# A change to a kernel

A Trainium2 kernel in Tile. Each change is traced through the code before it is run; then its result is given, and at the end why.

## The inputs

From the reference program:

~~~python
D_MODEL = 1024
BATCH = 1
SEQ = 512
DEPTH = 1
CHUNK = 64
N_META = 16
META_PAD = CHUNK - N_META
Q_BLOCK = 128
FOX_HEADS = 8
FOX_HEAD_DIM = 64
FOX_WIDTH = FOX_HEADS * FOX_HEAD_DIM
GDN_HEADS = 8
GDN_HEAD_DIM = 64
GDN_WIDTH = GDN_HEADS * GDN_HEAD_DIM
GDN_CONV = 4
D_FF = 2816
FFN_CONV = 3
IN_SPLITS = (3 * FOX_WIDTH, FOX_HEADS, 3 * GDN_WIDTH, GDN_WIDTH, GDN_HEADS, GDN_HEADS, 2 * D_MODEL)
IN_WIDTH = 3 * FOX_WIDTH + FOX_HEADS + 4 * GDN_WIDTH + 2 * GDN_HEADS + 2 * D_MODEL
RMS_EPS = 1e-6
NEG_INF = -1e30
kernel_name = "hybrid_fox_gdn_convffn_meta"
_first_inputs = setup_inputs
_narrow_inputs = setup_inputs
~~~

The reference program's inputs, by name, type and shape:

~~~text
x: float32 [1, 512, 1024]
meta_tokens: float32 [16, 1024]
w_in: float32 [1, 1024, 5656]
fgt_bias: float32 [1, 8]
gdn_conv_w: float32 [1, 4, 1536]
gdn_a_log: float32 [1, 8]
gdn_dt_bias: float32 [1, 8]
gdn_norm_w: float32 [1, 64]
gate_bias: float32 [1, 2048]
w_branch_fox: float32 [1, 512, 1024]
w_branch_gdn: float32 [1, 512, 1024]
w_out: float32 [1, 1024, 1024]
norm_mix_w: float32 [1, 1024]
norm_ffn_w: float32 [1, 1024]
ffn_w_up: float32 [1, 1024, 5632]
ffn_conv_w: float32 [1, 3, 5632]
ffn_conv_b: float32 [1, 5632]
ffn_w_down: float32 [1, 2816, 1024]
norm_final_w: float32 [1024]
~~~

## The kernel

This version passes the check below. Parts that the changes do not touch are left out, as marked.

~~~python
import math
from contextlib import ExitStack, nullcontext
import numpy as np
import concourse.bass as bass
import concourse.tile as tile
from concourse import mybir
from concourse._compat import with_exitstack
from concourse.bass_isa import ReduceOp
from concourse.masks import make_identity
F32 = mybir.dt.float32
F32R = mybir.dt.float32r
I32 = mybir.dt.int32
# ... lines 13 to 17 left out
P = 128
D = 1024
KT = D // P
T = 528
NM = 16
OFF = 14
TO = T - OFF
# ... lines 25 to 27 left out
NCH = 9
C = 64
TP = NCH * C
EPS = 1e-6
GATES = list(range(8, 16)) + list(range(8))
TMPB = {'y': 2, 'cv': 2, 'th': 1, 'sq': 1}
SZB = 2
SOLVEP = 300
BF_A = 3
BFM = (0, 1, 3)
BPARTS = 1
INORDER = ()
W0K = 2
CC_AT = 1
N_WARM = 8
LAG = 0
X_AHEAD = 1
XPRIO = 1000
CSTQ = 1
# ... lines 47 to 53 stand in the diff
SOON_W = 200
SOON_E = 200
SOON_B = 100
F2B = 4
# ... lines 58 to 78 stand in the diff
        if dbg is not None:
            dbg(nc, name, ap)
    keep = ctx.enter_context(tc.tile_pool(name="keep", bufs=1))
    wraw = ctx.enter_context(tc.tile_pool(name="wraw", bufs=3))
    whi = ctx.enter_context(tc.tile_pool(name="whi", bufs=2))
    wlo = ctx.enter_context(tc.tile_pool(name="wlo", bufs=2))
    dram = ctx.enter_context(tc.tile_pool(name="dram", bufs=1, space=DRAM))
    mmp = ctx.enter_context(tc.tile_pool(name="mmp", bufs=3, space=PSUM))
    cst = keep.tile([P, C_N], F32, name="cst")
    prm = keep.tile([P, PG_N], F32, name="prm")
    ident = keep.tile([P, P], F32, name="ident")
    ones = keep.tile([P, P], F32, name="ones")
    epsb = keep.tile([P, 2], F32, name="epsb")
    dve.memset(ones, 1.0)
    dve.memset(epsb[:, 0:1], EPS)
    dve.memset(epsb[:, 1:2], 64.0 * EPS)
    make_identity(nc, ident)
    warm = mmp.tile([P, 512], F32, tag="mm", name="ps_warm")
    for i in range(N_WARM):
        pe.matmul(warm[:, 0:P], ident, ident, start=True, stop=True)
    def weights(src, k, name, eng=None, parts=1, cut=True):
        n = k * P
        raw = wraw.tile([P, 8 * P], F32, tag="raw", name=f"raw_{name}")
        hi = whi.tile([P, 8 * P], F32R, tag="hi", name=f"hi_{name}")
        lo = wlo.tile([P, 8 * P], F32R, tag="lo", name=f"lo_{name}")
        step = n // parts
# ... lines 105 to 107 left out
        with tc.high_priority(offset=SOON_W):
            for a in range(0, n, step):
                act.activation(hi[:, a:a + step], raw[:, a:a + step], AF.Copy)
                (eng or dve).tensor_tensor(lo[:, a:a + step], raw[:, a:a + step], hi[:, a:a + step].bitcast(F32), op=ALU.subtract)
        return hi, lo
    def product(ps, wh, wl, xh, xl, k0, k, a, b, first=True, last=True, w0=0):
        for i in range(k):
            ws = slice((w0 + i) * P, (w0 + i + 1) * P)
            pe.matmul(ps, wh[:, ws], xh[:, k0 + i, a:b], start=first and i == 0, stop=False)
            pe.matmul(ps, wh[:, ws], xl[:, k0 + i, a:b], start=False, stop=False)
            pe.matmul(ps, wl[:, ws], xh[:, k0 + i, a:b], start=False, stop=last and i == k - 1)
# ... lines 119 to 123 left out
    def norm_scale(pl, y, parts, n):
        v = pl.tile([P, n], F32, tag="nv", bufs=1, name="nv")
        t = pl.tile([P, n], F32, tag="nt", bufs=1, name="nt")
        for ps, a, b in parts:
            act.activation(y[:, a:b], ps, AF.Ln, scale=1.0 / D, bias=epsb[:, 0:1])
            dve.tensor_scalar(v[:, a:b], ps, 1.0 / D, EPS, op0=ALU.mult, op1=ALU.add)
        act.activation(y, y, AF.Exp, scale=-0.5)
        dve.tensor_tensor(t, y, y, op=ALU.mult)
        dve.scalar_tensor_tensor(t, t, -0.5, v, op0=ALU.mult, op1=ALU.mult)
        dve.scalar_tensor_tensor(y, t, 1.5, y, op0=ALU.add, op1=ALU.mult)
    ld = dram.tile([NCH, 4, P, C], F32, name="ld")
# ... lines 135 to 140 left out
    qd = dram.tile([12, P, T], F32, name="qd")
# ... lines 142 to 145 left out
    def bank(tag, name):
        return gps.tile([P, 512], F32, tag=tag, name=name, bufs=2 if tag == "a" else 3)
# ... lines 148 to 150 left out
    xh = projp.tile([P, KT, T], F32R, name="xh")
    xl = projp.tile([P, KT, T], F32R, name="xl")
    rstd = projp.tile([P, T], F32, name="rstd")
    rstdh = projp.tile([P, T], F32, name="rstdh")
    HALF = ((0, 264), (264, T))
    HALFO = ((OFF, OFF + 258), (OFF + 258, T))
    early = [(0, p) for p in range(4)] + [(1, g) for g in GATES[:N_EARLY]]
    early[X_AT:X_AT] = [(2, j) for j in range(3, 3 + N_FOX)]
    order, rest = list(range(9)), [(13, 17, 33)[kind] + i for kind, i in early]
    for step in PLAN.split():
# ... lines 161 to 166 left out
    for p in range(4):
        order += [33 + j for j in range(max(3 * p, 3 + N_FOX), 3 * p + 3)]
        order += [late_gates.pop(0) for _ in range(min(LATE[p], len(late_gates)))]
    order += late_gates
    ready, begun = {}, {}
    def w_in_tile(i):
        ready[i] = weights(w_in[i].rearrange("p k c -> p (k c)"), KT, f"in{i}", dve)
    def begin(i, halves, banks="mm"):
# ... lines 175 to 179 left out
        for h, (a, b) in enumerate(halves):
            tag = banks if isinstance(banks, str) else banks[h]
            ps = mmp.tile([P, 512], F32, tag="mm", name=f"ps_in{i}") if tag == "mm" else bank(tag, f"ps_in{i}")
# ... lines 183 to 194 left out
    with tc.tile_pool(name="inp", bufs=1) as inp:
        xr = inp.tile([P, KT, T], F32, name="xr")
        nc.scalar.dma_start(prm, par)
        w01, raw01 = [], []
        for i in range(2):
            raw01.append(wraw.tile([P, 8 * P], F32, tag="raw", name=f"raw_in{i}"))
            w01.append((inp.tile([P, 8 * P], F32R, name="hi_in0"), inp.tile([P, 8 * P], F32R, name="lo_in0")) if i == 0 else
                       (whi.tile([P, 8 * P], F32R, tag="hi", name="hi_in1"), wlo.tile([P, 8 * P], F32R, tag="lo", name="lo_in1")))
# ... lines 203 to 212 left out
        for k in range(KT):
            g = prm[:, PG_MIX + k:PG_MIX + k + 1]
            with tc.high_priority(offset=XPRIO):
                act.activation(xh[:, k, :], xr[:, k, :], AF.Copy, scale=g)
                if k in w01_at:
                    for i in range(2):
                        hi, lo = w01[i]
                        act.activation(hi[:, w01_at[k]], raw01[i][:, w01_at[k]], AF.Copy)
                dve.scalar_tensor_tensor(xl[:, k, :], xr[:, k, :], g, xh[:, k, :].bitcast(F32), op0=ALU.mult, op1=ALU.subtract)
                if k in w01_at:
                    for i in range(2):
                        hi, lo = w01[i]
# ... lines 225 to 240 left out
        parts = []
# ... lines 242 to 267 left out
        act.activation(gt, gt, AF.Tanh, bias=gbh[:, i:i + 1])
# ... lines 269 to 289 left out
    def fox_tiles(pl, pairs):
# ... lines 291 to 293 left out
        for h2 in range(2):
# ... lines 295 to 297 left out
        pool.tensor_copy(vh[:, :, 1, :], ones[:, 0:1].unsqueeze(2).broadcast_to([P, 5, C]))
# ... lines 299 to 304 left out
    def fox_q(p):
# ... lines 306 to 314 left out
        for h2 in range(2):
            r, q = slice(h2 * C, (h2 + 1) * C), slice((1 - h2) * C, (2 - h2) * C)
            act.activation(QH[r, h2, :], qf[r, 2:TO], AF.Copy)
            act.activation(QH[q, h2, :], qf[r, 2:TO], AF.Copy)
            dve.tensor_tensor(QL[r, h2, :], qf[r, 2:TO], QH[r, h2, :].bitcast(F32), op=ALU.subtract)
    def fox_k(p):
# ... lines 321 to 324 left out
        if 0 < p and 3 * p + 1 < 3 + N_FOX:
            nc.sync.dma_start(kf[:, 0:T], qd[3 * p + 1, :, 0:T])
# ... lines 327 to 329 left out
        for h2 in range(2):
            r, q = slice(h2 * C, (h2 + 1) * C), slice((1 - h2) * C, (2 - h2) * C)
            act.activation(KS[r, h2, 0:T], kf[r], AF.Copy)
            dve.tensor_tensor(KS[q, h2, 0:T], kf[r], KS[r, h2, 0:T].bitcast(F32), op=ALU.subtract)
    def fox_v(p):
        vf = fox.tmp(f"vf{p}")
        VH, VL = fox.vh[p], fox.vl[p]
        def evac(ps, a, b):
            dve.tensor_tensor(vf[:, a:b], ps, rstd[:, a:b], op=ALU.mult)
        if 0 < p and 3 * p + 2 < 3 + N_FOX:
            nc.sync.dma_start(vf[:, 0:T], qd[3 * p + 2, :, 0:T])
        else:
            project(35 + 3 * p, HALF, evac)
        pv = fox.bank("ps_fv")
        pw = fox.bank("ps_fw")
        for j in range(4):
            pe.transpose(pv[:, j * P:(j + 1) * P], vf[:, j * P:(j + 1) * P], ident)
        pe.transpose(pw[0:NM, 0:P], vf[:, SEQ:T], ident)
        act.activation(fox.vt[p], pv[0:NM, 0:P], AF.Copy)
        for ps, js, n in ((pv, slice(0, 4), P), (pw, slice(4, 5), NM)):
            src = ps[0:n, 0:(js.stop - js.start) * P].rearrange("p (j a c) -> p j a c", a=2, c=C)
            hi, lo = VH[0:n, js, 0:3:2, :], VL[0:n, js, 0:3:2, :]
            act.activation(hi, src, AF.Copy)
            dve.tensor_tensor(lo, src, hi.bitcast(F32), op=ALU.subtract)
    def fox_scores(p, h2):
# ... lines 355 to 357 left out
        for j, (c0, n, m0, dw, so, po) in enumerate(KTL):
            np_ = P if j < 4 else NM
            ps = fox.bank("ps_s")
            ks = slice(j * P, j * P + np_)
            pe.matmul(ps[0:np_, m0:], ks_[:, h2, ks], qh[:, h2, m0:], start=True, stop=False)
            pe.matmul(ps[0:np_, m0:], ks_[:, h2, ks], ql[:, h2, m0:], start=False, stop=True)
            nb = negc[0:np_, j, h:h + 1]
            mask = cst[0:np_, C_M0:C_M0 + dw] if j == 0 else cst[0:np_, C_M1:C_M1 + dw]
            dve.scalar_tensor_tensor(s[0:np_, so:so + dw], ps[0:np_, c0:c0 + dw], nb, mask,
                                     op0=ALU.add, op1=ALU.add)
            if n > dw:
                act.activation(s[0:np_, so + dw:so + n], ps[0:np_, c0 + dw:], AF.Identity, bias=nb)
            if j == 1:
                if MXC:
                    act.activation(mx[:, 0:c0], s[:, 0:c0], AF.Copy)
# ... lines 373 to 379 left out
        for j, (c0, n, m0, dw, so, po) in enumerate(KTL):
            np_ = P if j < 4 else NM
            dve.tensor_tensor(s[0:np_, so:so + n], s[0:np_, so:so + n], mb[0:np_, c0:], op=ALU.subtract)
        act.activation(s[:, 0:1328], s[:, 0:1328], AF.Exp, scale=0.5)
        act.activation(s[0:NM, 1328:], s[0:NM, 1328:], AF.Exp, scale=0.5)
        return s
    def fox_values(p, h2, s, den):
        VH, VL, PH, PL = fox.vh[p], fox.vl[p], PHb[h2], PLb[h2]
        r, q = slice(h2 * C, (h2 + 1) * C), slice((1 - h2) * C, (2 - h2) * C)
        for np_, a, b, po in ((P, 0, 1184, 0), (P, 1184, 1328, 1296), (NM, 1328, NS, 1440)):
            hi, lo = PH[0:np_, po:po + b - a], PL[0:np_, po:po + b - a]
            act.activation(hi, s[0:np_, a:b], AF.Copy)
            dve.tensor_tensor(lo, s[0:np_, a:b], hi.bitcast(F32), op=ALU.subtract)
        o = fps.tile([P, 512], F32, tag="o", bufs=2, name="ps_fo")
        vs = slice(h2, h2 + 2)
        for j, (c0, n, m0, dw, so, po) in enumerate(KTL):
            pr = slice(po - (c0 - m0), po + n)
            for t, (v, w) in enumerate(((VH, PH), (VH, PL), (VL, PH))):
                pe.matmul(o[:, m0:], v[:, j, vs, :].rearrange("p a c -> p (a c)"), w[:, pr],
                          start=j == 0 and t == 0, stop=j == 4 and t == 2)
        n = 1 if p < 3 else C
        act.activation(den[r.start:r.start + n], o[q.start:q.start + n], AF.Copy)
        act.activation(ofT[r, p, 2:], o[r], AF.Copy)
    with ExitStack() as gctx:
        gp = gctx.enter_context(tc.tile_pool(name="gp", bufs=1))
        subp = proj_ctx.enter_context(tc.tile_pool(name="sp", bufs=1, side="right"))
        ep_ctx = ExitStack()
        ep = ep_ctx.enter_context(tc.tile_pool(name="ep", bufs=1, side="right"))
        def tmp(tag, name):
            return ep.tile([P, T], F32, tag=tag, name=name, bufs=TMPB[tag])
        def main(ap):
            return ap.rearrange("p (n c) -> p n c", c=C)
        hmE = ep.tile([104, P], F32R, name="hmE")
        pool.memset(hmE.bitcast(F32), 0.0)
        dve.tensor_copy(hmE[0:40].rearrange("p (a b) -> p a b", b=C),
# ... lines 415 to 423 stand in the diff
        R1, R2, KB, AB = [], [], [], ep.tile([104, 2, TP], F32R, name="AB")
        def chunk_constants():
            for i in range(2):
                r1 = ep.tile([104, 4, 2, C], F32R, name=f"r1_{i}")
                pool.tensor_tensor(r1, cst[0:104, C_R1:C_R1 + 128].rearrange("p (b c) -> p b c", b=2).unsqueeze(1).broadcast_to([104, 4, 2, C]),
                                   cst[0:104, C_PM:C_PM + 4].unsqueeze(2).unsqueeze(3).broadcast_to([104, 4, 2, C]), op=ALU.mult)
                R1.append(r1)
                r2 = ep.tile([104, 2, C], F32R, name=f"r2_{i}")
                pool.tensor_tensor(r2, cst[0:104, C_R2:C_R2 + C].unsqueeze(1).broadcast_to([104, 2, C]),
                                   cst[0:104, C_HM2:C_HM2 + 2].unsqueeze(2).broadcast_to([104, 2, C]), op=ALU.mult)
                R2.append(r2)
                kb = ep.tile([P, 4, P], F32, name=f"kb_{i}")
# ... lines 436 to 442 stand in the diff
        def evac_small(ps, a, b):
            t = VB.rearrange("p a b c -> p (a b c)")[:, 512 + a:512 + b]
            dve.tensor_tensor(t[0:72, :b - a], ps[0:72, :], rstd[0:72, a:b], op=ALU.mult)
            sc, bi = cst[0:72, C_SG:C_SG + 1], sbs
            if a == 0:
                act.activation(xs[:, 0:NM], t[0:72, 0:NM], AF.Identity, scale=sc, bias=bi)
                act.activation(xs[:, P:P + 248], t[0:72, NM:264], AF.Identity, scale=sc, bias=bi)
            else:
                act.activation(xs[:, P + 248:], t[0:72, :264], AF.Identity, scale=sc, bias=bi)
        project(0, HALF, evac_small)
        W = 5 * 24
        ps = bank("a", "ps_t")
        for j in range(5):
            pe.transpose(ps[:, j * 72:(j + 1) * 72], xs[:, j * P:(j + 1) * P], ident[0:72, 0:72])
        sx, sp, se, s2, sr = (og[:, 640 + i * W:640 + (i + 1) * W] for i in range(5))
        sx, sp = (t.rearrange("p (a b) -> p a b", b=24) for t in (sx, sp))
        for g in range(3):
            dve.tensor_copy(sx[:, :, g * 8:(g + 1) * 8],
                            ps[:, 0:360].rearrange("p (j g) -> p j g", g=72)[:, :, g * 32:g * 32 + 8])
        sxf = sx.rearrange("p a b -> p (a b)")
        act.activation(se, sxf, AF.Abs)
        act.activation(se, se, AF.Exp, scale=-1.0)
        dve.tensor_scalar(s2, se, 2.0, None, op0=ALU.add)
        dve.reciprocal(s2, s2)
        dve.tensor_tensor(se, se, s2, op=ALU.mult)
        dve.tensor_tensor(s2, se, se, op=ALU.mult)
        dve.tensor_scalar(sr, s2, 1.0 / 17, None, op0=ALU.mult)
        for m in (15, 13, 11, 9, 7, 5, 3):
            dve.scalar_tensor_tensor(sr, sr, 1.0 / m, s2, op0=ALU.add, op1=ALU.mult)
        dve.tensor_scalar(s2, se, 2.0, None, op0=ALU.mult)
# ... lines 473 to 506 stand in the diff
        CUT = NM + 256
        def gdn_tile(kind, pair, ss=None):
            idx = kind * 4 + pair
            y = tmp("y", f"y{idx}")
            def evac(ps, a, b):
                dve.tensor_tensor(y[:, a:b], ps, rstdh[:, a:b], op=ALU.mult)
            project(1 + idx, HALF, evac)
            cw = prm[:, PG_GC + 4 * idx:PG_GC + 4 * idx + 4]
            a = tmp("cv", f"cv{idx}")
            act.activation(a, y[:, 0:T], AF.Copy, scale=cw[:, 3:4])
            for j in range(1, 4):
                dve.scalar_tensor_tensor(a[:, j:], y[:, 0:T - j], cw[:, 3 - j:4 - j], a[:, j:],
                                         op0=ALU.mult, op1=ALU.add)
            th = tmp("th", f"th{idx}")
            act.activation(th, a, AF.Tanh)
            if kind == 2:
                dve.scalar_tensor_tensor(a, th, 1.0, a, op0=ALU.add, op1=ALU.mult)
                return a
            d0, d1 = kq[:, pair, kind, 0, 0:NM], kq[:, pair, kind, 1:, :]
            dve.scalar_tensor_tensor(d0, th[:, 0:NM], 1.0, a[:, 0:NM], op0=ALU.add, op1=ALU.mult)
            dve.scalar_tensor_tensor(d1, main(th[:, NM:]), 1.0, main(a[:, NM:]), op0=ALU.add, op1=ALU.mult)
            sq = tmp("sq", f"sq{idx}")
            sqh, sql = (subp.tile([P, 1024], F32R, tag=t, name=n)[:, 0:T] for t, n in (("LS", f"sqh{idx}"), ("X", f"sql{idx}")))
            for t in (sqh, sq):
                act.activation(t[:, 0:NM], d0, AF.Square)
                act.activation(main(t[:, NM:T]), d1, AF.Square)
            dve.tensor_tensor(sql, sq, sqh.bitcast(F32), op=ALU.subtract)
            sel = selR[:, pair * 8:pair * 8 + 8]
            for i, t in enumerate((sqh, sql)):
                first, last = pair == 0 and i == 0, pair == 3 and i == 1
                pe.matmul(ss[0][0:8, 0:CUT], sel, t[:, 0:CUT], start=first, stop=last)
# ... lines 538 to 544 stand in the diff
                    t0 = NM + i * P if w == P else 0
                    pe.transpose(pv[0:w, i * P:(i + 1) * P], v[:, t0:t0 + w], ident)
                for i in range(2 if w == P else 1):
                    ns, r, w2 = slice(1 + i, NCH, 2) if w == P else slice(0, 1), slice(i * C, i * C + min(w, C)), min(w, C)
# ... lines 549 to 596 stand in the diff
            r1, r2, kb = R1[n % 2], R2[n % 2], KB[n % 2]
            for p in range(4):
                act.activation(r1[0:40, p], AB[0:40, :, cols].bitcast(F32), AF.Copy, scale=cst[0:40, C_PM + p:C_PM + p + 1])
            for h2 in range(2):
                act.activation(r2[64:104, h2], AB[64:104, 0, cols].bitcast(F32), AF.Copy, scale=cst[64:104, C_HM2 + h2:C_HM2 + h2 + 1])
            for h2 in range(2):
                rows = slice(h2 * C, (h2 + 1) * C)
                act.activation(kb[rows, :, rows], kq[rows, :, 0, n, :], AF.Copy)
            r1f = r1.rearrange("p a b c -> p (a b c)")
            pd = bank("a", "ps_d")
            pe.matmul(pd, r2.rearrange("p a b -> p (a b)"), r1f, start=True, stop=True)
            dx = ep.tile([P, 512], F32, tag="dx", bufs=2, name="dx")
            act.activation(dx, pd, AF.Exp)
            pa = bank("b", "ps_e")
            pe.matmul(pa, hmE, r1f, start=True, stop=True)
            ex = ep.tile([P, 512], F32, tag="ex", bufs=2, name="ex")
            act.activation(ex, pa, AF.Exp)
            pk = bank("b", "ps_kk")
            for p in range(4):
                pe.matmul(pk[:, p * P:(p + 1) * P], kb[:, p, :], kq[:, p, :, n, :],
                          start=True, stop=True)
            dve.tensor_tensor(LA[:, n].rearrange("p a b c -> p (a b c)"), pk, dx, op=ALU.mult)
            if n % 2 == 0 and n < NCH - 1:
                pt = bank("a", "ps_kt")
                for p in range(4):
                    pe.transpose(pt[:, p * P:(p + 1) * P], kq[:, p, 0, n:n + 2, :].rearrange("p a b -> p (a b)"), ident)
# ... lines 623 to 630 stand in the diff
            dve.tensor_tensor(kqn, kqn, ex.rearrange("p (a b c) -> p a b c", a=4, b=2), op=ALU.mult)
        LA2 = LA.rearrange("p n q w c -> p (n q) w c")
        def solve(L, Y, m, sub):
            np_ = L.shape[0]
            pool.memset(Y, 0.0)
            pool.memset(Y.rearrange("p a b -> p (a b)")[:, 0::m + 1], 1.0)
            for j in range(m - 1):
                w = m - 1 - j
                t = sub()[0:np_, 0:(j + 1) * w].rearrange("p (a b) -> p a b", b=w)
                dve.tensor_tensor(t, L[:, j, j + 1:].unsqueeze(1).broadcast_to([np_, j + 1, w]),
                                  Y[:, 0:j + 1, j:j + 1].broadcast_to([np_, j + 1, w]), op=ALU.mult)
                dve.tensor_tensor(Y[:, 0:j + 1, j + 1:], Y[:, 0:j + 1, j + 1:], t, op=ALU.subtract)
        def solve_meta():
            L0, X0 = (subp.tile([P, 1024], F32, tag=t, name=n)[0:8, 0:256].rearrange("p (a b) -> p a b", b=16)
                      for t, n in (("LS", "L0"), ("X", "X0")))
# ... lines 646 to 649 left out
            for h2 in range(2):
                nc.sync.dma_start(LA[h2 * C:h2 * C + 16, 0, :, 0, 0:16],
                                  x0d[h2 * 4:h2 * 4 + 4].rearrange("m s c -> s m c"))
        TZ = gp.tile([P, 32, 32], F32, name="TZ")
        def solve_blocks(_):
            LS, X = (subp.tile([P, 1024], F32, tag=n, name=n).rearrange("p (a b) -> p a b", b=32) for n in ("LS", "X"))
# ... lines 656 to 658 left out
            with tc.high_priority(offset=SOLVEP):
                solve(LS, X, 32, lambda: subp.tile([P, 256], F32, tag="sub", name="sub"))
                act.activation(LS[0:C], X[0:C].rearrange("p s c -> p c s"), AF.Copy)
            nc.sync.dma_start(td, LS[0:C])
            nc.sync.dma_start(xd, X)
# ... lines 664 to 669 left out
        def join_blocks(g):
            ms = range(g * 16, g * 16 + 16)
            pz = bank("a", "ps_z3")
# ... lines 673 to 676 left out
            for r in range(0, P, C):
                act.activation(TZ[r + 32:r + C, ms.start:ms.stop], pz[r + 32:r + C].rearrange("p (a b) -> p a b", b=32),
                               AF.Copy, scale=-1.0)
            pz = bank("a", "ps_z4")
# ... lines 681 to 684 left out
            for r in range(0, P, C):
                act.activation(LA2[r:r + 32, 4 + ms.start:4 + ms.stop, 0, 32:],
                               pz[r:r + 32].rearrange("p (a b) -> p a b", b=32), AF.Copy)
        S = gp.tile([P, 4, C], F32, name="S")
        ssn_, rsn_, rsv_ = (gp.tile([P, 3, 3, 4], F32, name=n) for n in ("ssn", "rsn", "rsv"))
        rst_ = gp.tile([P, 3, 3, 4], F32, name="rst")
        ON = []
        def heads(ps, o, lhsT, rhs, pairs, start=True, stop=True):
            for p in pairs:
                for h2 in range(2):
                    rows = slice(h2 * C, (h2 + 1) * C)
                    pe.matmul(ps[rows, o + p * C:o + (p + 1) * C], lhsT(rows, p), rhs[rows, p, :],
                              start=start is True or start == p, stop=stop, skip_group_check=start is not True)
        def chunk_step(n):
            p1, p2 = bank("b", "ps_1"), bank("b", "ps_2")
            kt = KTn[n] if n < NCH - 1 else None
            vn = gp.tile([P, 4, C], F32, tag="vn", bufs=2, name="vn")
            scd = r = None
            if n:
                r = gp.tile([P, 4, C], F32, tag="r", bufs=2, name="r")
                if n < NCH - 1:
                    scd = gp.tile([P, 4, C], F32, tag="scd", bufs=2, name="scd")
                    dve.tensor_tensor(scd, S, cd[:, :, n:n + 1].broadcast_to([P, 4, C]), op=ALU.mult)
            with tc.high_priority(offset=URGENT):
                for g in range(0, 4, GRP):
                    pairs, ps, pc = range(g, g + GRP), slice(g, g + GRP), slice(g * C, (g + GRP) * C)
                    if n:
                        heads(p1, 0, lambda rows, p: kq[rows, p, 0, n, :], S, pairs)
                        dve.tensor_tensor(r[:, ps], VB[:, n, ps], p1[:, pc].rearrange("p (a b) -> p a b", b=C), op=ALU.subtract)
                    heads(p1, 256, lambda rows, p: LA[rows, n, p, 0, :], r if n else VB[:, 0], pairs)
                    if n:
                        heads(p2, 0, lambda rows, p: kq[rows, p, 1, n, :], S, pairs, start=0, stop=False)
                    act.activation(vn[:, ps].rearrange("p a b -> p (a b)"), p1[:, 256 + g * C:256 + (g + GRP) * C], AF.Copy)
                    if n < NCH - 1:
                        heads(p1, 0, lambda rows, p: kt[rows, p, :], vn, pairs)
                        src = p1[:, pc].rearrange("p (a b) -> p a b", b=C)
                        if n:
                            dve.tensor_tensor(S[:, ps], scd[:, ps], src, op=ALU.add)
                        else:
                            dve.tensor_copy(S[:, ps], src)
            heads(p2, 0, lambda rows, p: LA[rows, n, p, 1, :], vn, range(4), start=None if n else 0)
            o = gp.tile([P, 256], F32, tag="o", bufs=4, name="o")
            act.activation(o, p2[:, 0:256], AF.Copy)
            sq = gp.tile([P, 256], F32, tag="osq", name="osq")
            act.activation(sq, o, AF.Square)
            dve.tensor_reduce(ssn_[:, n // 3, n % 3, :], sq.rearrange("p (a b) -> p a b", b=C), axis=AX.X, op=ALU.add)
            ON.append(o)
        def chunk_norm(i):
            ssn, rsn, rsv, t = (t[:, i] for t in (ssn_, rsn_, rsv_, rst_))
            dve.tensor_scalar(rsv, ssn, 1.0 / C, EPS, op0=ALU.mult, op1=ALU.add)
            dve.tensor_scalar(t.bitcast(I32), rsv.bitcast(I32), 1, None, op0=ALU.logical_shift_right)
            dve.tensor_scalar(rsn.bitcast(I32), t.bitcast(I32), -1.0, float(0x5f3759df), op0=ALU.mult, op1=ALU.add)
            for _ in range(3):
                dve.tensor_tensor(t, rsn, rsn, op=ALU.mult)
                dve.scalar_tensor_tensor(t, t, -0.5, rsv, op0=ALU.mult, op1=ALU.mult)
                dve.scalar_tensor_tensor(rsn, t, 1.5, rsn, op0=ALU.add, op1=ALU.mult)
        def chunk_out(n):
            o = ON[n]
            o3 = o.rearrange("p (a b) -> p a b", b=C)
            dve.tensor_tensor(o3, o3, rsn_[:, n // 3, n % 3, :].unsqueeze(2).broadcast_to([P, 4, C]), op=ALU.mult)
            po = bank("a", "ps_o")
            for j in range(2):
                pe.transpose(po[:, j * P:(j + 1) * P], o[:, j * P:(j + 1) * P], ident)
            lo, w, first = (0, 2, OFF) if n == 0 else (2 + (n - 1) * C, C, 0)
            sz = gp.tile([P, 4, C], F32, tag="sz", bufs=SZB, name="sz")[:, :, 0:w]
            nc.sync.dma_start(sz, zd[:, :, lo:lo + w].rearrange("q p c -> p q c"))
            dve.scalar_tensor_tensor(ogT[:, :, lo:lo + w],
                                     po[:, 0:256].rearrange("p (a b) -> p a b", b=C)[:, :, first:first + w],
                                     prm[:, PG_NW:PG_NW + 1], sz, op0=ALU.mult, op1=ALU.mult)
# ... lines 754 to 793 left out
    with ExitStack() as fctx:
# ... lines 795 to 797 left out
        fps = fps_ctx.enter_context(tc.tile_pool(name="fps", bufs=1, space=PSUM, reuse_waits="tile"))
# ... lines 799 to 810 left out
        fox.pool, fox.bufs = fp, 2
        fox.tmp = lambda name: (fox.fx.tile([P, T], F32, tag="tmp", bufs=2, name=name) if name in FXT
                                else f2.tile([P, T], F32, tag="tmp", name=name))
        fox.bank = lambda name: fps.tile([P, 512], F32, tag="s", bufs=3, name=name)
# ... lines 815 to 818 left out
        for h2 in range(2):
# ... lines 820 to 896 left out
        dve.tensor_tensor(lo, src, hi.bitcast(F32), op=ALU.subtract)
# ... lines 898 to 912 left out
    for e in range(KT):
        wh, wl, w0 = branch_weights(w_bg, "bg", e)
# ... lines 915 to 924 left out
    h2 = late.tile([P, KT, TO], F32, name="h2")
# ... lines 926 to 928 left out
    with ExitStack() as bctx:
# ... lines 930 to 950 left out
        for e in range(KT):
            wh, wl, w0, pss = begun_bf.pop(e, None) or (*branch_weights(w_bf, "bf", e), None)
# ... lines 953 to 986 left out
        parts = []
        for a, b in HO:
            ps = mmp.tile([P, 512], F32, tag="mm", name="ps_n2")[:, :b - a]
            pe.matmul(ps, ones, acc[:, a:b], start=True, stop=True)
            parts.append((ps, a, b))
        with tc.high_priority():
            norm_scale(bp, rstd2, parts, TO)
        note("h2", h2.rearrange("p a b -> p (a b)"))
    rb_ctx.close()
    mix_ctx.close()
    with ExitStack() as uctx:
# ... lines 998 to 1003 left out
        def up_tile(i):
            wh, wl = weights(w_up[i].rearrange("p k c -> p (k c)"), KT, f"up{i}")
# ... lines 1006 to 1010 left out
            w = prm[:, PG_FC + 3 * i:PG_FC + 3 * i + 3]
            o = utmp(f"v{i}")[:, 0:SEQ]
            act.activation(o, y[:, 2:], AF.Identity, scale=w[:, 2:3], bias=prm[:, PG_FB + i:PG_FB + i + 1])
            dve.scalar_tensor_tensor(o, y[:, 1:TO - 1], w[:, 1:2], o, op0=ALU.mult, op1=ALU.add)
            dve.scalar_tensor_tensor(o, y[:, 0:SEQ], w[:, 0:1], o, op0=ALU.mult, op1=ALU.add)
            return o
        for f in range(FT):
# ... lines 1018 to 1022 left out
            if f == 0:
                note("act0", g)
        acc = ap.tile([P, SEQ], F32, name="acc3")
        rstd3 = ap.tile([P, SEQ], F32, name="rstd3")
        def down_weights(e, c):
            k0, kn = ((0, 8), (8, 8), (16, 6))[c]
            return k0, kn, weights(w_down[e, :, k0:k0 + kn].rearrange("p k c -> p (k c)"), kn, f"dn{e}_{c}")
        def residual(e, ps, a, b):
            h3 = h2[:, e, 2 + a:2 + b]
            dve.tensor_tensor(h3, h3, ps, op=ALU.add)
            if e == 0:
                act.activation(acc[:, a:b], h3, AF.Square)
            else:
                sq = utmp("sq3")[:, 0:b - a]
                act.activation(sq, h3, AF.Square)
                if e < KT - 1 or a == 0:
                    pool.tensor_tensor(acc[:, a:b], acc[:, a:b], sq, op=ALU.add)
            act.activation(h3, h3, AF.Copy, scale=prm[:, PG_FIN + e:PG_FIN + e + 1])
            return sq if e else None
        ln_exp_table()
        for e in range(KT - 1):
            ps = mmp.tile([P, 512], F32, tag="mm", name="ps_dn")
            for c in range(3):
                k0, kn, (wh, wl) = down_weights(e, c)
                product(ps, wh, wl, fh, fl, k0, kn, 0, SEQ, first=c == 0, last=c == 2)
            residual(e, ps, 0, SEQ)
        dw = {}
        def last_half(a, b, parts):
            for c, i, n in parts:
                if c not in dw or (a and c == 0):
                    dw[c] = down_weights(KT - 1, c)
                k0, kn, (wh, wl) = dw[c]
                first, last = (c, i) == (2 if a else 0, 0), (c, i + n) == ((0, 8) if a else (2, 6))
                product(ps[a], wh, wl, fh, fl, k0 + i, n, a, b, first=first, last=last, w0=i)
        def scaled(i, a, b):
            h3 = h2[:, 2 * i:2 * i + 2, 2 + a:2 + b]
            dve.tensor_tensor(h3, h3, rstd3[:, a:b].unsqueeze(1).broadcast_to([P, 2, b - a]), op=ALU.mult)
            (nc.sync if i % 2 else nc.scalar).dma_start(out[:, 2 * i:2 * i + 2, a:b], h3)
        ps = {a: mmp.tile([P, 512], F32, tag="mm", name="ps_dn")[:, 0:256] for a in (0, 256)}
# ... lines 1062 to 1065 left out
        with tc.high_priority():
            residual(KT - 1, ps[0], 0, 256)
            with behind(pe):
                pe.matmul(pn[0], ones, acc[:, 0:256], start=True, stop=True)
# ... lines 1070 to 1073 left out
        pe.matmul(pn[256], ones, acc[:, 256:SEQ], start=True, stop=False)
        last_half(256, SEQ, TAIL2)
        with tc.high_priority():
            sq = residual(KT - 1, ps[256], 256, SEQ)
            pe.matmul(pn[256], ones, sq, start=False, stop=True)
# ... lines 1079 to 1085 left out
def _tiles(w):
    k, n = w.shape
    return np.ascontiguousarray(w.reshape(k // P, P, n // P, P).transpose(2, 1, 0, 3))
def _twos(t):
    n, p, k, m = t.shape
    return np.ascontiguousarray(t.reshape(n // 2, 2, p, k, m).transpose(0, 2, 1, 3, 4).reshape(n // 2, p, 2 * k, m))
def _cols(v):
    return v.reshape(-1, P).T
def _constants():
    r = np.arange(P)
    live = (r % 32) < 8
    hm = (live[:, None] & ((r % 2)[:, None] == np.arange(2))).astype(np.float32)
    pm = (live[:, None] & (((r % 8) // 2)[:, None] == np.arange(4))).astype(np.float32)
    sg = np.where(r < 64, -1.0, 1.0).astype(np.float32)[:, None]
    sel = (np.arange(8)[None, None, :] == 2 * np.arange(4)[None, :, None] + (r // C)[:, None, None])
    s, c = (r % C)[:, None], np.arange(C)[None, :]
    rows = np.concatenate([np.arange(8, 32), np.arange(40, 64), np.arange(72, 88)])
    mask = np.zeros((P, 2, C))
    mask[rows] = np.stack([np.where(s[:C] < c, 0.0, NEG), np.where(s[:C] <= c, 0.0, NEG)], 1)
    pick = np.zeros((P, C))
    pick[rows] = np.eye(C)
    pm[rows], hm2 = 1.0, hm.copy()
    hm2[rows] = 1.0
    lhs, rhs = live & (r < C), live & (r >= C)
    r1, r2 = mask + rhs[:, None, None], pick + lhs[:, None]
    ab = np.where((r < 32)[:, None, None], mask, 0.0)
    ab[72:88, 0] = pick[72:88]
# ... lines 1113 to 1119 stand in the diff
    w = a["w_in"][0]
    small = np.zeros((D, P), np.float32)
    small[:, 0:8] = w[:, 1536:1544]
    small[:, 32:40] = w[:, 3592:3600]
    small[:, 64:72] = w[:, 3600:3608]
    q0 = 1544
    chan = np.arange(512).reshape(2, 2, 2, C).transpose(0, 2, 1, 3).reshape(-1)
    fox = [w[:, j * 512 + p * P:j * 512 + (p + 1) * P] for p in range(4) for j in range(3)]
    w_in = np.concatenate([small, w[:, q0 + 512:q0 + 1024], w[:, q0:q0 + 512], w[:, q0 + 1024:q0 + 1536],
                           w[:, 3080:3592][:, chan], w[:, 3608:5656]] + fox, 1)
    up = a["ffn_w_up"][0].reshape(D, 2, FT, P).transpose(0, 2, 1, 3).reshape(D, 2 * DFF)
    fc = a["ffn_conv_w"][0].reshape(3, 2, FT, P).transpose(3, 2, 1, 0).reshape(P, 2 * FT * 3)
    fb = a["ffn_conv_b"][0].reshape(2, FT, P).transpose(2, 1, 0).reshape(P, 2 * FT)
    gcw = a["gdn_conv_w"][0].reshape(4, 3, 4, P)[:, [1, 0, 2]].transpose(3, 1, 2, 0).reshape(P, 48)
# ... lines 1134 to 1141 stand in the diff
    return {
        "xT": np.ascontiguousarray(x.T.reshape(KT, P, T).transpose(1, 0, 2)),
        "w_in": _tiles(w_in),
        "w_bg": _twos(_tiles(a["w_branch_gdn"][0][chan])),
        "w_bf": _twos(_tiles(a["w_branch_fox"][0])),
        "w_out": _tiles(a["w_out"][0]),
# ... lines 1148 to 1156 stand in the diff
    nc = bacc.Bacc("TRN2", target_bir_lowering=False, num_devices=1)
    arrays = layout(inputs)
    args = [nc.dram_tensor(n, arrays[n].shape, F32, kind="ExternalInput").ap() for n in _INS]
    out = nc.dram_tensor("out", (P, KT, SEQ), F32, kind="ExternalOutput").ap()
    with tile.TileContext(nc, schedule_with_timeline_sim=True) as tc:
        hybrid_block(tc, *args, out)
    r = run_bass_kernel_spmd(nc, [arrays], core_ids=[0])
    got = r.results[0]["out"]
    return np.ascontiguousarray(got.transpose(2, 1, 0).reshape(1, SEQ, D))
~~~

## The check

Each version is built for the chip and then run in the instruction-level simulator with its race detector on. The run must end, and the outputs must be finite and agree with the reference within bounds. A version can fail by a data race, a semaphore race, a deadlock, NaN or inf, wrong values, a read of memory that it has not written, or a refusal by the build. The simulator fills memory that was never written with NaN and refuses most reads of bytes that still belong to an earlier tile. Tile gives a tile its slot at its first write; tiles of one tag take their slots in the order in which the code first writes them, while other ready work may be reordered; a deadlock over slots is found when the kernel is built.

## Change 1, to the kernel above

~~~diff
--- before.py
+++ after.py
@@ -47,7 +47,7 @@
 MXC = 1
 FQP = 200000
 FXT = ("qf2", "kf2")
-LATE = (0, 3, 3, 2)
+LATE = (1, 3, 2, 2)
 BEHIND = 0
 URGENT = 100000
 FOXP = 100000
@@ -58,21 +58,24 @@
 GRP = 4
 N_EARLY = 11
 N_FOX = 3
-X_AT = 4
+X_AT = 6
 TAIL1 = [(2, 0, 6), (1, 0, 2)]
 TAIL2 = [(1, 2, 6), (0, 0, 8)]
 TAIL_N = 1
-PLAN = "p0 m v0 p1 v1 v2 p2 p3 p4 p5 v3 p6 p7 p8 f t0 F F s0 f f q0 f u0 k0 f u1 w0 f s1 f f s2 s3 s4 s5 f a0 f f F f s6 a1 f s7 s8 f f"
+PLAN = "p0 m v0 p1 v1 v2 p2 p3 p4 p5 v3 p6 p7 p8 f t0 F F s0 f f f q0 f u0 k0 u1 w0 f s1 f f s2 s3 s4 s5 f a0 f f F F s6 a1 f s7 s8 f f"
 NEG = -1e30
 LN_EXP = "natural_log_exp_and_others"
-PG_MIX, PG_FFN, PG_FIN, PG_GB, PG_SB, PG_AL, PG_NW = 0, 8, 16, 24, 40, 41, 42
-PG_GC, PG_FC, PG_FB = 43, 91, 223
-PG_N = 267
+PG_MIX, PG_FFN, PG_FIN, PG_GB, PG_SB, PG_AL, PG_NW = 0, 8, 16, 24, 40, 41, 49
+PG_GC, PG_FC, PG_FB = 50, 98, 230
+PG_N = 274
 C_HM, C_PM, C_SG, C_SEL, C_M0, C_M1, C_HM2, C_R1, C_R2, C_AB = 0, 2, 6, 7, 39, 151, 279, 281, 409, 473
 C_N = 601
+AR = 104
+T_X = 6 * 128
+T_M = T_X + 5 * 2 * AR
 @with_exitstack
 def hybrid_block(ctx: ExitStack, tc: tile.TileContext, xT, w_in, w_bg, w_bf, w_out, w_up, w_down,
-                 par, consts, out, dbg=None):
+                 par, consts, tabs, out, dbg=None):
     nc = tc.nc
     act, dve, pool, pe = nc.scalar, nc.vector, nc.gpsimd, nc.tensor
     def note(name, ap):
@@ -415,9 +418,8 @@
                         cst[0:40, C_HM:C_HM + 2].unsqueeze(2).broadcast_to([40, 2, C]))
         selR = ep.tile([P, 32], F32R, name="selR")
         pool.tensor_copy(selR, cst[:, C_SEL:C_SEL + 32])
-        nA = gp.tile([8, 1], F32, name="nA")
-        act.activation(nA, prm[0:8, PG_AL:PG_AL + 1], AF.Exp)
-        dve.tensor_scalar(nA, nA, -1.0, None, op0=ALU.mult)
+        eA = gp.tile([P, 8], F32, name="eA")
+        act.activation(eA, prm[:, PG_AL:PG_AL + 8], AF.Exp)
         sbs = gp.tile([72, 1], F32, name="sbs")
         dve.tensor_tensor(sbs, prm[0:72, PG_SB:PG_SB + 1], cst[0:72, C_SG:C_SG + 1], op=ALU.mult)
         VB = gp.tile([P, NCH, 4, C], F32, name="VB")
@@ -436,7 +438,7 @@
                 pool.memset(kb, 0.0)
                 KB.append(kb)
             for w in range(2):
-                pool.tensor_copy(main(AB[:, w]), cst[0:104, C_AB + w * C:C_AB + (w + 1) * C].unsqueeze(1).broadcast_to([104, NCH, C]))
+                pool.tensor_copy(AB[:, w, NM:C], cst[0:104, C_AB + w * C + NM:C_AB + (w + 1) * C])
         og = ogT.rearrange("p a b -> p (a b)")
         xs = og[0:72, 0:5 * P]
         pool.memset(xs[:, 0:P], 0.0)
@@ -473,34 +475,63 @@
         dve.scalar_tensor_tensor(sr, sr, 1.0, s2, op0=ALU.add, op1=ALU.mult)
         dve.scalar_tensor_tensor(sp.rearrange("p a b -> p (a b)"), sxf, 0.0, sr, op0=ALU.max, op1=ALU.add)
         LA = gp.tile([P, NCH, 4, 2, C], F32, name="LA")
-        rows = LA.rearrange("p a b c d -> p (a b c d)")
-        lf, lnb, g, smask, cs, c528, gc, lnk = (rows[0:8, i * TP:(i + 1) * TP] for i in range(8))
-        lnq = lf
-        psm = bank("a", "ps_m")
-        for gi, (row, sc) in enumerate(((lf, -1.0), (lnb, -1.0), (g, nA))):
-            pr = bank("a", "ps_r")
-            pe.transpose(psm[0:8, gi * P:(gi + 1) * P], sp[:, 0, gi * 8:(gi + 1) * 8], ident)
-            for j in range(4):
-                pe.transpose(pr[0:8, j * P:(j + 1) * P], sp[:, j + 1, gi * 8:(gi + 1) * 8], ident)
-            dve.tensor_scalar(row[:, 0:NM], psm[0:8, gi * P:gi * P + NM], sc, None, op0=ALU.mult)
-            dve.tensor_scalar(row[:, NM:C], psm[0:8, gi * P + NM:gi * P + C], 0.0, None, op0=ALU.mult)
-            dve.tensor_scalar(row[:, C:], pr[0:8, :], sc, None, op0=ALU.mult)
-        pool.memset(smask, 1.0)
-        dve.tensor_tensor_scan(cs, smask, lf, 0.0, op0=ALU.mult, op1=ALU.add)
-        dve.tensor_copy(c528[:, 0:NM], cs[:, 0:NM])
-        dve.tensor_copy(c528[:, NM:T], cs[:, C:])
-        pool.memset(main(smask)[:, :, 0:1], 0.0)
-        dve.tensor_tensor_scan(gc, smask, g, 0.0, op0=ALU.mult, op1=ALU.add)
+        LAf = LA.rearrange("p a b c d -> p (a b c d)")
+        tab = LAf[:, 2304:2304 + T_M + 1]
+        nc.sync.dma_start(tab, tabs)
+        within, later0, later1, upto, in0, in1 = (tab[:, i * P:(i + 1) * P] for i in range(6))
+        X = tab[:, T_X:T_M].rearrange("p (j w r) -> p j w r", w=2, r=AR)
+        dve.tensor_scalar(sp[:, 0], sp[:, 0], tab[:, T_M:T_M + 1], None, op0=ALU.mult)
+        sp0, sp1, sp2 = (sp[:, :, i * 8:(i + 1) * 8] for i in range(3))
+        at = 640 + 5 * W
+        g, gc, gb, gl, t0, t1 = (og[:, at + i * 40:at + (i + 1) * 40].rearrange("p (j h) -> p j h", h=8) for i in range(6))
+        before = og[:, at + 240:at + 272].rearrange("p (j h) -> p j h", h=8)
+        dve.scalar_tensor_tensor(g, sp2, -1.0, eA.unsqueeze(1).broadcast_to([P, 5, 8]), op0=ALU.mult, op1=ALU.mult)
+        dve.tensor_copy(before[:, 0], sp0[:, 0])
+        for j in range(1, 4):
+            dve.tensor_tensor(before[:, j], before[:, j - 1], sp0[:, j], op=ALU.add)
         negc = mixp.tile([P, 5, 8], F32, name="negc")
         ps = bank("a", "ps_c")
-        for j in range(5):
-            w = min(P, T - j * P)
-            pe.transpose(ps[0:w, j * 8:(j + 1) * 8], c528[:, j * P:j * P + w], ident[0:8, 0:8])
-        dve.tensor_scalar(negc[:, 0:4], ps[:, 0:32].rearrange("p (a b) -> p a b", b=8), -2.0, None, op0=ALU.mult)
-        dve.tensor_scalar(negc[0:16, 4], ps[0:16, 32:40], -2.0, None, op0=ALU.mult)
-        note("c528", c528[:, 0:T])
-        note("gc", gc)
-        note("lnb", lnb)
+        for k, (lhs, rhs, a, b) in enumerate(((later0, sp0[:, 1:5], 0, 4), (upto, sp0[:, 0:1], 0, 1),
+                                              (later1, sp0[:, 1:5], 1, 5), (ones, before, 1, 5))):
+            pe.matmul(ps[:, a * 8:b * 8], lhs, rhs, start=k == 0, stop=k == 3, skip_group_check=True)
+        act.activation(negc.rearrange("p a b -> p (a b)"), ps[:, 0:40], AF.Copy, scale=2.0)
+        ps = bank("a", "ps_g")
+        for k, lhs in enumerate((within, in0, in1)):
+            pe.matmul(ps[:, k * 40:(k + 1) * 40], lhs, g, start=True, stop=True)
+        act.activation(gc.rearrange("p a b -> p (a b)"), ps[:, 0:40], AF.Copy)
+        tot = ps[:, 40:120].rearrange("p (i j h) -> p i j h", i=2, h=8)
+        cd = gp.tile([P, 4, NCH], F32, name="cd")
+        for h2 in range(2):
+            r = slice(h2 * C, (h2 + 1) * C)
+            act.activation(cd[r, :, 0], tot[r, 0, 0, h2:8:2], AF.Exp)
+            for i in range(2):
+                act.activation(cd[r, :, 1 + i:NCH:2], tot[r, i, 1:5, h2:8:2].rearrange("p j a -> p a j"), AF.Exp)
+        for i in range(2):
+            r = slice(i * C, (i + 1) * C)
+            dve.tensor_tensor(gl[r], tot[r, i], gc[r], op=ALU.subtract)
+        dve.tensor_tensor(gb, gc, sp1, op=ALU.subtract)
+        tokf = gp.tile([P, 5, 2, 8], F32, name="tokf")
+        act.activation(tokf[:, :, 0, :], sp1, AF.Exp, scale=-1.0)
+        def token_log(kind, ss, sc):
+            row, bi = xs[0:8], epsb[0:8, kind:kind + 1]
+            act.activation(row[:, 0:NM], ss[0][0:8, 0:NM], AF.Ln, scale=sc, bias=bi)
+            act.activation(row[:, P:P + 256], ss[0][0:8, NM:CUT], AF.Ln, scale=sc, bias=bi)
+            act.activation(row[:, P + 256:], ss[1][0:8, 0:256], AF.Ln, scale=sc, bias=bi)
+            ps = bank("a", "ps_l")
+            for j in range(5):
+                pe.transpose(ps[:, j * 8:(j + 1) * 8], row[:, j * P:(j + 1) * P], ident[0:8, 0:8])
+            return ps[:, 0:40].rearrange("p (j h) -> p j h", h=8)
+        def to_rows(w, parts, n):
+            for t, c in parts:
+                hi = X[:, :, w, c:c + 8]
+                dve.tensor_copy(hi.bitcast(F32R), t)
+                dve.tensor_tensor(X[:, :, w, c + 32:c + 40].bitcast(F32R), t, hi, op=ALU.subtract)
+            ps, pm = bank("a", "ps_x"), bank("a", "ps_xm")
+            for j in range(1, 5):
+                pe.transpose(ps[0:n, (j - 1) * P:j * P], X[:, j, w, 0:n], ident)
+            pe.transpose(pm[0:n, 0:P], X[:, 0, w, 0:n], ident)
+            act.activation(AB[0:n, w, C:], ps[0:n, :], AF.Copy)
+            act.activation(AB[0:n, w, 0:NM], pm[0:n, 0:NM], AF.Copy)
         kq = gp.tile([P, 4, 2, NCH, C], F32, name="kq")
         pool.memset(kq[:, :, :, 0, NM:], 0.0)
         pool.memset(VB[:, 0], 0.0)
@@ -538,7 +569,6 @@
                 pe.matmul(ss[1][0:8, 0:256], sel, t[:, CUT:], start=first, stop=last)
         def v_tile(p):
             v = gdn_tile(2, p)
-            beta = tokf[:, :, 0, :].rearrange("p n (a b) -> p n a b", b=2)[:, :, p, :]
             for m, w in ((4, P), (1, NM)):
                 pv = bank("a", "ps_vt")
                 for i in range(m):
@@ -549,48 +579,29 @@
                     for h2 in range(2):
                         dve.tensor_tensor(VB[h2 * C:h2 * C + w2, ns, p, :],
                                           pv[r, 0:m * P].rearrange("p (n h c) -> p n h c", h=2, c=C)[:, :, h2, :],
-                                          beta[0:w2, ns, h2].unsqueeze(2).broadcast_to([w2, m, C]), op=ALU.mult)
+                                          tokf[r, 1:5, 0, 2 * p + h2].unsqueeze(2).broadcast_to([w2, m, C]) if w == P else
+                                          tokf[0:w2, 0:1, 0, 2 * p + h2].unsqueeze(2).broadcast_to([w2, m, C]), op=ALU.mult)
         if CC_AT < 0:
             with behind(pool):
                 chunk_constants()
-        for kind, row, sc in ((0, lnk, 1.0), (1, lnq, 64.0)):
+        for kind, sc in ((0, 1.0), (1, 64.0)):
             ss = [bank("b", "ps_ss"), bank("b", "ps_ss")]
             for pair in range(4):
                 gdn_tile(kind, pair, ss)
             if kind == CC_AT:
                 with behind(pool):
                     chunk_constants()
-            bi = epsb[0:8, kind:kind + 1]
-            act.activation(row[:, 0:C], ss[0][0:8, 0:C], AF.Ln, scale=sc, bias=bi)
-            act.activation(row[:, C:C + 256], ss[0][0:8, NM:CUT], AF.Ln, scale=sc, bias=bi)
-            act.activation(row[:, C + 256:], ss[1][0:8, 0:256], AF.Ln, scale=sc, bias=bi)
+            ln = token_log(kind, ss, sc)
+            if kind == 0:
+                dve.scalar_tensor_tensor(t0, ln, -0.5, gb, op0=ALU.mult, op1=ALU.add)
+                dve.scalar_tensor_tensor(t1, ln, -0.5, gc, op0=ALU.mult, op1=ALU.subtract)
+                dve.scalar_tensor_tensor(gl, ln, -0.5, gl, op0=ALU.mult, op1=ALU.add)
+                act.activation(tokf[:, :, 1, :], gl, AF.Exp)
+                to_rows(0, ((t0, 0), (t1, 64)), AR)
+            else:
+                dve.scalar_tensor_tensor(t0, ln, -0.5, gc, op0=ALU.mult, op1=ALU.add)
+                to_rows(1, ((t0, 0),), 40)
         note("kq", kq.rearrange("p a b c d -> p (a b c d)"))
-        ar, br, kl = [g, smask], cs, c528
-        bh = ep.tile([8, TP], F32R, tag="bh", bufs=1, name="bh")
-        dve.tensor_tensor(kl, gc, lnb, op=ALU.add)
-        dve.scalar_tensor_tensor(ar[0], lnk, -0.5, kl, op0=ALU.mult, op1=ALU.add)
-        dve.scalar_tensor_tensor(ar[1], lnq, -0.5, gc, op0=ALU.mult, op1=ALU.add)
-        dve.scalar_tensor_tensor(br, lnk, -0.5, gc, op0=ALU.mult, op1=ALU.subtract)
-        dve.tensor_tensor(main(kl), main(br), main(gc)[:, :, C - 1:C].broadcast_to([8, NCH, C]), op=ALU.add)
-        for w in range(2):
-            dve.tensor_copy(AB[0:8, w], ar[w])
-            dve.tensor_tensor(AB[32:40, w], ar[w], AB[0:8, w].bitcast(F32), op=ALU.subtract)
-        dve.tensor_copy(bh, br)
-        dve.tensor_copy(AB[64:72, 0], bh.bitcast(F32))
-        dve.tensor_tensor(AB[96:104, 0], br, bh.bitcast(F32), op=ALU.subtract)
-        tokf = gp.tile([C, NCH, 2, 8], F32, name="tokf")
-        ps = bank("a", "ps_f")
-        for n in range(NCH):
-            for w, row in enumerate((lnb, kl)):
-                pe.transpose(ps[0:C, (n * 2 + w) * 8:(n * 2 + w + 1) * 8], row[:, n * C:(n + 1) * C], ident[0:8, 0:8])
-        act.activation(tokf, ps[0:C, 0:144].rearrange("p (a b c) -> p a b c", a=NCH, b=2), AF.Exp)
-        cdr = gp.tile([8, 4, NCH], F32, name="cdr")
-        dve.tensor_tensor(cdr, main(gc)[:, :, C - 1].unsqueeze(1).broadcast_to([8, 4, NCH]),
-                          cst[0:8, C_PM:C_PM + 4].unsqueeze(2).broadcast_to([8, 4, NCH]), op=ALU.mult)
-        ps = bank("a", "ps_cd")
-        pe.matmul(ps[:, 0:36], hmE[0:8].bitcast(F32), cdr.rearrange("p a b -> p (a b)"), start=True, stop=True)
-        cd = gp.tile([P, 4, NCH], F32, name="cd")
-        act.activation(cd.rearrange("p a b -> p (a b)"), ps[:, 0:36], AF.Exp)
         KTn = []
         def chunk_pre(n):
             cols = slice(n * C, (n + 1) * C)
@@ -623,8 +634,9 @@
                 for i in range(2):
                     kt = gp.tile([P, 4, C], F32, tag="kt", bufs=NCH - 1, name="kt")
                     ptv = pt[i * C:(i + 1) * C].rearrange("p (a b c) -> p a b c", b=2, c=C)
+                    tr = slice(0, C) if n + i == 0 or (n + i) % 2 else slice(C, P)
                     for h2 in range(2):
-                        f = tokf[:, n + i, 1, :].rearrange("p (a b) -> p a b", b=2)[:, :, h2].unsqueeze(2).broadcast_to([C, 4, C])
+                        f = tokf[tr, (n + i + 1) // 2, 1, h2:8:2].unsqueeze(2).broadcast_to([C, 4, C])
                         dve.tensor_tensor(kt[h2 * C:(h2 + 1) * C], ptv[:, :, h2, :], f, op=ALU.mult)
                     KTn.append(kt)
             kqn = kq[:, :, :, n, :]
@@ -1113,7 +1125,11 @@
     m0 = np.where(r[:, None] <= np.arange(112)[None, :] + NM, 0.0, NEG)
     m1 = np.where(r[:, None] <= np.arange(128)[None, :], 0.0, NEG)
     parts = [hm, pm, sg, sel.reshape(P, 32), m0, m1, hm2, r1.reshape(P, 2 * C), r2, ab.reshape(P, 2 * C)]
-    return np.ascontiguousarray(np.concatenate([q.astype(np.float32) for q in parts], 1))
+    t, u = r[:, None], r[None, :]
+    sums = [(t <= u) & (t // C == u // C), t <= u - NM, t <= u + P - NM, t <= u, t + 0 * u < C, t + 0 * u >= C]
+    abt = np.tile(ab[:AR].transpose(2, 1, 0), (2, 1, 1))
+    tabs = [*sums, np.tile(abt[:, None], (1, 5, 1, 1)).reshape(P, -1), t < NM]
+    return [np.ascontiguousarray(np.concatenate([q.astype(np.float32) for q in p], 1)) for p in (parts, tabs)]
 def layout(inputs):
     a = {k: np.asarray(v) for k, v in inputs.items()}
     x = np.concatenate([a["meta_tokens"], a["x"][0]], 0)
@@ -1134,8 +1150,7 @@
     sb = np.zeros((P, 1), np.float32)
     sb[0:8, 0] = a["fgt_bias"][0]
     sb[64:72, 0] = a["gdn_dt_bias"][0]
-    al = np.zeros((P, 1), np.float32)
-    al[0:8, 0] = a["gdn_a_log"][0]
+    al = np.broadcast_to(a["gdn_a_log"][0], (P, 8))
     nw = np.concatenate([a["gdn_norm_w"][0]] * 2)[:, None]
     par = np.concatenate([_cols(a["norm_mix_w"][0]), _cols(a["norm_ffn_w"][0]), _cols(a["norm_final_w"]),
                           _cols(a["gate_bias"][0]), sb, al, nw, gcw, fc, fb], 1)
@@ -1148,9 +1163,10 @@
         "w_up": _tiles(up),
         "w_down": _tiles(a["ffn_w_down"][0]),
         "par": np.ascontiguousarray(par),
-        "consts": _constants(),
+        "consts": _constants()[0],
+        "tabs": _constants()[1],
     }
-_INS = ["xT", "w_in", "w_bg", "w_bf", "w_out", "w_up", "w_down", "par", "consts"]
+_INS = ["xT", "w_in", "w_bg", "w_bf", "w_out", "w_up", "w_down", "par", "consts", "tabs"]
 def kernel(**inputs):
     import concourse.bacc as bacc
     from concourse.bass_utils import run_bass_kernel_spmd
~~~

### Trace

1. The diff, in order.
 - `LATE`, `X_AT` and `PLAN` move the emission of early and late projection tiles.
 - `PG_*`: the A-log column becomes eight columns.
 - `AR`, `T_X`, `T_M`: offsets of a new input `tabs`.
 - `nA` [8,1] becomes `eA` [P,8].
 - The `AB` constant copy shrinks to columns NM:C.
 - The row-form scans are replaced by token-form sums: `tab` inside `LA`, scratch inside `og`, banks `ps_c`, `ps_g`, `ps_l`, `ps_x`, `ps_xm` of tag "a".
 - `v_tile` and `chunk_pre` index the new `tokf` [P,5,2,8].
 - `bh`, `cdr` and the old `tokf` go.
 - The host side builds `tabs` and the wider `al`.

2. Parameter offsets. 41+8=49, one column gives 50, 48 give 98, 132 give 230, 44 give 274. `par` concatenates sb, al (P,8), nw, gcw, fc, fb in that order. They agree.

3. `tabs` width. Six 128-column masks make 768 = `T_X`. `abt` is (C,2,104) tiled to (128,2,104), repeated five times: 1040 columns, so `T_M` = 1808, plus `t < NM`: 1809. The slice `LAf[:, 2304:4113]` fits in 9·512 = 4608. The argument order and `_INS` match. The DMA writes every byte of `tab` before the first read, `sp[:, 0]` times `tab[:, T_M]`.

4. Does anything overwrite `tab` early? It covers LA chunks 4 (second half) to 8. The printed LA writers are `chunk_pre`, `solve_meta` and `join_blocks`, all emitted after `to_rows(1, ...)`. Tile orders the overlapping accesses.

5. Scratch in `og`. `xs` is 0:640, the five softplus buffers are 640:1240, and `at` = 1240. Six slices of 40 end at 1480, `before` at 1512. `chunk_out` writes `ogT` columns up to 514 in four pairs, so the flat size is at least 2056. No overlap.

6. Forget-gate sum. For position 128j+u, tile j+1 contributes where t ≤ u−16: `later0` with `sp0[:,1:5]` into columns 0:32. Tile j contributes where t ≤ u+112: `later1` into 8:40. For j=0, tile 0 gives `upto`, masked past token 16. For j=1 the previous whole tile is `before[:,0]`; for j=4 `before[:,3]` holds tiles 0 to 3. This matches the old −2·cumsum of −softplus, now scale 2.0.

7. Accumulation bits in `ps_c`. k=0 starts and clears the bank, writing 0:32. k=1 adds on 0:8. k=2 adds on 8:32 and overwrites 32:40, whose bits are clear. k=3 adds on 8:40. As the Trainium skill's PSUM page states, a matmul without the first flag adds where the bit is set and overwrites elsewhere. Columns 0:8 never see `stop=True`, but that page gives `last_mm` no effect on the hardware, and `skip_group_check=True` is passed.

8. Chunk sums. `within` gives the cumulative sum inside 64 tokens; `in0` and `in1` give half totals on all 128 outputs. Each of the three matmuls in `ps_g` is a finished group on its own columns, so clearing bits leaves the data. `cd[r,:,1+i:9:2]` takes tile j, half i, which is chunk 1+2(j−1)+i: 1,3,5,7 and 2,4,6,8. Shapes are [64,4,4] both sides after the rearrange. Chunk 0 reads `tot[r,0,0,...]`, [64,4].

9. `gl` is total minus `gc` per half, then −0.5·ln; the old `kl` is the same. `gb` = gc − sp1 equals gc + lnb. t0 and t1 match `ar[0]`, `br`, and later `ar[1]`.

10. `token_log`. It writes xs columns 0:16, 128:384 and 384:640 on rows 0:8. Are 16:128 written? `pool.memset(xs[:, 0:P], 0.0)` wrote them and `evac_small` leaves them alone, so the transposes read zeros. The `ss` reads, 0:16, 16:272 and 0:256, lie inside the matmul outputs. Outputs are [128,8] with `ident[0:8,0:8]`.

11. `to_rows`. X holds masks from the DMA at rows 8:32 and picks at 72:88; hi/lo go to 0:8/32:40 and 64:72/96:104. The transposed tile gives `AB[0:104,0,C:]` and `AB[0:104,0,0:16]`; for w=1 only 0:40. `chunk_pre` reads rows 0:40 of both w and 64:104 of w=0. Columns 16:64 come from the pool copy in `chunk_constants`, emitted at kind 1 before any `chunk_pre`. It no longer touches the columns that kind 0 wrote, so the later copy destroys nothing. Writing `hi.bitcast(F32R)` rounds, and the subtraction keeps the remainder, as before.

12. Bank slots. `ps_l` is last read by the vector operations before `to_rows` makes `ps_x` and `ps_xm`. At most two "a" banks are needed together, with `bufs=2`. Two `ps_ss` of three "b" banks are held. No slot cycle.

13. `tokf` readers. For w=P, `tokf[r,1:5,0,2p+h2]` is [64,4] against chunks 1+i,3+i and so on. For w=16 it is [16,1]. In `chunk_pre`, chunk 0 takes tile 0 low, chunk 1 tile 1 low, chunk 2 tile 1 high, chunk 7 tile 4 low. Inputs with unequal starts are one PSUM and one SBUF operand; the skill's Vector page restricts two SBUF inputs.

14. Padding of chunk 0. Formerly the padded columns carried gc, so a_c+b_s was about gc_end−gc_s. Now a_c is 0, and for real s the exponent is −0.5·ln−gc_s, uncancelled. `pk` is zero there since `kq[:, :, :, 0, NM:]` is zeroed. The product is 0 unless the Exp reaches inf, which would give NaN. That needs −gc above roughly 88 within 16 tokens, over 5 per token. The input distributions are not printed; ordinary decay values stay well below. This remains open but unlikely.

15. Plan counts. Before: 15 `f` and 3 `F`; after: 14 and 4. Both make 18, the length of `early` (4+11+3). `LATE` distributes five late gates as 1,3,1 where it gave 0,3,2. The same lists feed `order`, but the consumers of `F` and of the late gates are left out, so this cannot be fully closed.

16. Space. `bh`, `cdr` and the larger old `tokf` leave; `prm` grows by 28 bytes and `eA` is 32. Net less.

17. Weighing. No certain fault appears. What stays open is the uncancelled exponent in padded columns and the unseen plan code. The riskiest new access is the table inside LA with X rewritten in place; it is closed by both `to_rows` calls preceding every `chunk_pre`. The forecast is that the version passes.

Verdict before the run: it passes the check (chance of passing: 77 in 100).

### Result

The version produced NaN or inf.

~~~text
NonfiniteError: dt.float32@ps_d_1077_set:[[512, 128], [1, 512]]_acted has 6912 nonfinite elements, 10.546875%
~~~

## Trying a fix

Step 14 named it. In chunk 0's `ps_d` the overflow takes 48 padded columns for both w: 6912 = 96 · 72, so 72 of 128 token-head pairs overflow `Exp`. `AB[:, w, NM:C]` lacks the `gc` that cancels `-gc`; `to_rows` must supply it, since X already holds it.

~~~diff
--- before.py
+++ after.py
@@ -438,6 +438,4 @@
                 pool.memset(kb, 0.0)
                 KB.append(kb)
-            for w in range(2):
-                pool.tensor_copy(AB[:, w, NM:C], cst[0:104, C_AB + w * C + NM:C_AB + (w + 1) * C])
         og = ogT.rearrange("p a b -> p (a b)")
         xs = og[0:72, 0:5 * P]
@@ -532,5 +530,5 @@
             pe.transpose(pm[0:n, 0:P], X[:, 0, w, 0:n], ident)
             act.activation(AB[0:n, w, C:], ps[0:n, :], AF.Copy)
-            act.activation(AB[0:n, w, 0:NM], pm[0:n, 0:NM], AF.Copy)
+            act.activation(AB[0:n, w, 0:C], pm[0:n, 0:C], AF.Copy)
         kq = gp.tile([P, 4, 2, NCH, C], F32, name="kq")
         pool.memset(kq[:, :, :, 0, NM:], 0.0)
~~~

Tokens 16 to 63 of tile 0 carry a zero log norm, zero `sp1` and the constant `gc`, so each padded exponent is `gc_end - gc_s` plus the norm term, or zero between padded tokens. `X` supplies the same masks and picks, so the pool copy is not needed; rows 40:104 of w=1 are never read. No tile or bank is added. The risk left is a second fault behind the NaN, in values or the left-out plan code. Chance of passing: 85 in 100.

The patched version passed the check.

The run confirms that carrying tile 0's padded tokens into `AB` cures the non-finite values; the patched version was not run on a chip. Dropping the constant copy, a part of the change, was not tested alone. "`to_rows` must supply it" is too strong: a masking value in rows 0:8 of the padded columns would also bound the exponent. No second place needs mending in the printed lines.

## Why change 1 failed

The rule that decides is arithmetic: fp32 exp above roughly 88 overflows, and a zero factor afterwards does not help. The zeroed `kq` padding makes `pk` zero there, but `pk` times `dx` is then 0·inf, which is NaN in `LA`.

Before the change the scan carried the last `gc` through the padding, so the two halves of the exponent cancelled. What the chip's Exp returns for such inputs is not shown here.

The trace in hindsight. Step 14 reached the place and then excused it. It wrote "The product is 0 unless the Exp reaches inf" and set it aside with "ordinary decay values stay well below", although it had just said that the input distributions are not printed. Nothing printed bounds `gc`: `g` is minus softplus times `exp(A_log)`, and `gc` adds it over up to 16 tokens.

The removed code showed the protection. `dve.tensor_scalar(row[:, NM:C], ..., 0.0, ...)` made g zero in the padding, and `dve.tensor_copy(AB[0:8, w], ar[w])` took the padded columns into `AB` with the rest, so the difference was at most 0, apart from the logarithm terms. The change still makes g zero there, through the mask on `sp[:, 0]`; what it lost is the carried `gc` in those columns of `AB`. That loss should have outweighed the closed steps. Step 17 instead called the table inside `LA` the riskiest new access and forecast a pass.

Of the constant copy, step 11 asked only where it is emitted and whether it destroys columns that kind 0 wrote. It did not read the values placed in 16:64, rows 0:8. Its claim about overwriting holds, and so do the recounts in steps 3, 5 and 15. The same step had the better source in view: the mask rows of `X` span the padded tokens of tile 0 too, and the patched version takes them from there together with the carried `gc`.

To carry over. When a decay exponent a_c + b_s is rebuilt and padded columns get a constant in place of a carried cumulative sum, check each padded c against every real s for overflow before the multiply by zero. Without a printed bound on the sum, a zero factor after Exp closes nothing.
